# A change to a kernel

A Trainium2 kernel in raw Bass. Each change is traced through the code before it is run; then its result is given, and at the end why.

## The inputs

From the reference program:

~~~python
D_MODEL = 1024
BATCH = 1
SEQ = 1024
DEPTH = 1
PLE_DIM = 256
MLA_HEADS = 8
QK_NOPE = 64
QK_ROPE = 32
V_HEAD = 64
Q_LORA = 384
KV_LORA = 256
ROPE_THETA = 10000.0
Q_BLOCK = 128
SSM_WIDTH = 512
SSM_GROUP = 16
SSM_GROUPS = SSM_WIDTH // SSM_GROUP
SSM_STATE = 64
DT_MIN = 1e-3
DT_MAX = 1e-1
D_FF = 2816
LN_EPS = 1e-5
RMS_EPS = 1e-6
ALPHA = (2.0 * DEPTH) ** 0.25
BETA = (8.0 * DEPTH) ** -0.25
MLA_WIDTH = MLA_HEADS * V_HEAD
SPLIT_POINTS = (Q_LORA,
                Q_LORA + KV_LORA,
                Q_LORA + KV_LORA + QK_ROPE,
                Q_LORA + KV_LORA + QK_ROPE + SSM_WIDTH,
                Q_LORA + KV_LORA + QK_ROPE + SSM_WIDTH + D_MODEL)
IN_COLS = Q_LORA + KV_LORA + QK_ROPE + SSM_WIDTH + 2 * D_MODEL
_first_inputs = first_inputs
_narrow_inputs = first_inputs
CTX_LEN = 256
GRID_W = 64
N_MIXERS = 4
BRANCH_W = D_MODEL // 2
MIX_W = N_MIXERS * BRANCH_W
HEAD_DIM = 64
N_HEADS_A = BRANCH_W // HEAD_DIM
A_CONV = 4
RG_C = 8.0
B_CONV = 3
def setup_inputs(seed=0):
    out = dict(first_inputs(seed))
    for name, value in second_inputs(seed + 1).items():
        if name != "x":
            out[name + "_2"] = value
    return out
def setup_inputs(seed=0):
    import zlib
    import numpy as np
    out = dict(_drawn_inputs(seed))
    spreads = {}
    factors = {'ctx_2': 64.0,
     'c_ctx_2': 64.0,
     'mod_b_2': 8.0,
     'norm_g_2': 8.0,
     'a_wr_2': 64.0,
     'a_br_2': 64.0,
     'a_wi_2': 52.696,
     'a_bi_2': 64.0,
     'a_lam_2': 40.088,
     'b_conv_2': 3.737,
     'c_conv_2': 25.252,
     'c_ln_g_2': 200.0,
     'c_ln_b_2': 200.0,
     'c_pw_2': 7.765,
     'c_pw_b_2': 200.0,
     'd_w_2': 4.682,
     'd_b_2': 200.0,
     'd_scale_2': 31.169,
     'a_conv_2': 8.0}
    for name, (base, spread) in spreads.items():
        noise = np.random.default_rng([zlib.crc32(name.encode()), seed]).standard_normal(out[name].shape)
        drawn = base * np.exp(spread * noise) if base else spread * noise
        out[name] = __import__('jax').numpy.asarray(drawn.astype(out[name].dtype))
    for name, factor in factors.items():
        out[name] = (out[name] * factor).astype(out[name].dtype)
    return out
~~~

## The kernel

This version passes the check below. Parts that the changes do not touch are left out, as marked.

~~~python
import itertools
import numpy as np
import concourse.bass as bass
from concourse import mybir
from concourse.alu_op_type import AluOpType as ALU
F32 = mybir.dt.float32
F32R = mybir.dt.float32r
I32 = mybir.dt.int32
ACT = mybir.ActivationFunctionType
AX = mybir.AxisListType
ALPHA = 2.0 ** 0.25
LN_EPS = 1e-5
# ... lines 13 to 52 left out
    def inc(self, *event):
        self.n += self.step
        self.at[event] = self.n
        return self.sem, self.step
# ... lines 57 to 63 left out
    def wait_ge(self, *events):
        for sem, value in events:
            if value > self.seen.get(sem.name, 0):
                self.seen[sem.name] = value
                self.do.wait_ge(sem, value)
class Silent:
    def wait_ge(self, *a, **k):
        return self
# ... lines 72 to 76 left out
        self.n, self.at, self.ends, self.slot, self.before = n, 0, {}, {}, {}
# ... lines 78 to 92 left out
class Form:
    def __init__(self, kind, loads, piece):
        self.kind, self.loads, self.piece = kind, loads, piece
        self.places, self.before, self.raws = (), [], []
    def column(self):
        return 512 * (self.places[0] % 2) if self.kind != "split" else 0
    def slot(self):
        return self.places[0] // 2
def lay_out(entries):
    forms, order, at, lying, base = [], [0, 1, 2, 3, 4], 0, {}, None
    ring, turn = (), 0
    for u, (kind, zone, loads, piece) in enumerate(entries):
        f = Form(kind, loads, piece)
        forms.append(f)
        if kind == "raw":
# ... lines 108 to 125 left out
        else:
            done = {k: max(lying[2 * k], lying[2 * k + 1]) for k in base[:3]}
            k = base[3 + piece] if piece < 2 else sorted(done, key=done.get)[0]
# ... lines 129 to 136 left out
        f.before = sorted({lying[p] for p in f.places if p in lying})
# ... lines 138 to 140 left out
    for u, f in enumerate(forms):
        for n in f.loads if f.kind not in ("s2", "s4") else ():
# ... lines 143 to 155 left out
    assert list(slots) == sorted(slots)
    for u, f in enumerate(forms):
        f.raws = [ends[earlier[n]] for n in f.loads if n in earlier and forms[ends[earlier[n]]].kind == "raw"]
    return forms, slots, earlier, ends
class Units:
# ... lines 161 to 166 left out
    def next_half(self):
        while self.halved < self.limit:
# ... lines 169 to 172 left out
            if f.kind not in ("raw", "hold"):
# ... lines 174 to 182 left out
def build(nc, t, plan):
    base = -(-nc.sbuf_base // 64) * 64
    forms, raw_slots, raw_earlier, raw_ends = lay_out(plan)
# ... lines 186 to 192 left out
    ve = signal("vector_done", 1)
    po = signal("pool_done", 1)
    w_hi = signal("weight_hi_done", 1)
    w_lo = signal("weight_lo_done", 1)
# ... lines 197 to 202 left out
    PS = nc.alloc_psum_tensor("PS", [128, 8, 512], F32)
# ... lines 204 to 206 left out
    S2T, S4T = at("S2T", 172, [128, 512], F32), at("S4T", 174, [128, 512], F32)
# ... lines 208 to 235 left out
    S = at("S", 56, [128, 32, 2, 128], F32)
# ... lines 237 to 264 left out
    OTS = at("OTS", 88, [128, 2, 4, 1024], F32R)
    GA = at("GA", 56, [128, 8, 1024], F32)
    GYB = at("GYB", 120, [128, 8, 1024], F32)
    MH = at("MH", 56, [128, 8, 1024], F32R)
    ML = at("ML", 152, [128, 8, 1024], F32R)
    XA = at("XA", 88, [128, 8, 1024], F32)
    HSf = at("HSf", 152, [128, NHS, 2, 1024], F32)
    SQ = [at(f"SQ{k}", 154 + 4 * k, [128, 512], F32) for k in range(8)]
    GW = at("GW", 188.0625, [128, 5, 128], F32)
    HX = at("HX", 184, [128, 2, 512], F32)
    VA = at("VA", 56, [128, 1030], F32)
    XC = [at(f"XC{n}", 60.25 + 4 * n, [128, 1024], F32) for n in range(2)]
    RG = at("RG", 68.25, [128, 1024], F32)
    GG = at("GG", 72.25, [128, 1024], F32)
    YY = at("YY", 76.25, [128, 1024], F32)
    UU = at("UU", 80.25, [128, 1054], F32)
    CV = at("CV", 152, [128, 4, 1024], F32)
    CVH, CVL = at("CVH", 168, [128, 4, 1024], F32R), at("CVL", 152, [128, 4, 1024], F32R)
    PB = at("PB", 168, [128, 1026], F32)
    DV = at("DV", 172.03125, [128, 1024], F32)
    D = [at(f"D{j}", 176.03125 + 6 * j, [128, 1536], F32) for j in range(2)]
    CNT = at("CNT", 206, [128, 4, 80], F32)
    RW = at("RW", 168, [128, 6, 1024], F32)
    ZC = at("ZC", 60, [128, 4, 1024], F32)
    AC = at("AC", 152, [128, 2, 4, 1024], F32R)
    ACf = at("ACf", 152, [128, 2, 4, 1024], F32)
    CHI, CLO = CVS[:, :, 0:2], CVS[:, :, 2:4]
    cvec, STAT, GL = COLB[:, 0:16].rearrange("p (k v) -> p k v", v=2), COLB[:, 32:64], COLB[:, 64:96]
    GC = COLB[:, 96:136].rearrange("p (a k) -> p a k", k=8)
    HST = COLB[:, 136:152].rearrange("p (c n) -> p c n", n=2)
    AB = COLB[:, 152:184]
    MC = COLB[:, 184:312].rearrange("p (g a b) -> p g a b", a=2, b=2)
    EPS, DB = {LN_EPS: COLB[:, 312:313], RMS_EPS: COLB[:, 313:314]}, COLB[:, 314:318]
    SHIFT, SC_, GATE = (MOD[:, 8 * j:8 * j + 8, :] for j in range(3))
    DX, DL = scratch("DX", (128, 8, 1024)), scratch("DL", (128, 6, 1024))
    DCZ, DKM = scratch("DCZ", (4, 2, 128, 2, 4, 128)), scratch("DKM", (128, 32, 128))
    DO = scratch("DO", (128, 2, 1024))
    DGA, DGB, DGY = (scratch(name, (8, 128, 1024)) for name in ("DGA", "DGB", "DGY"))
    DX2, DC = scratch("DX2", (128, 8, 1024)), scratch("DC", (16, 128, 1024))
    sum_at, sum_free, sum_old = {}, {}, {}
    s2_before, s4_before = [], []
    for u, f in enumerate(forms):
        if f.kind == "s2":
            pieces = {forms[v].piece: v for v in range(u - 12, u + 12) if forms[v].kind == "cols" and forms[v].loads == (f.loads[0],)}
            sum_at[min(u, pieces[1])] = f.loads
            sum_free[f.loads[0]] = [pieces[0], *s2_before, *s4_before]
            sum_old[f.loads[0]] = [mm("wo", 2, 1)] if u > len(forms) // 2 else []
            s2_before = [u]
        elif f.kind == "s4":
            s4_before = [u]
    banks, tmps, misc = Ring(7), Ring(NTMP), Ring(2)
    T1 = {}
    for name, u in zip(("ln1", "ln3"), [u for u, f in enumerate(forms) if f.kind == "hold"]):
        a, b = 4 * forms[u].places[0], 4 * forms[u].places[2]
        T1[name] = (u, at(f"T1h_{name}", a, [128, 4, 512], F32R), at(f"T1l_{name}", b, [128, 4, 512], F32R),
                    at(f"T1f_{name}", b, [128, 4, 512], F32))
    def col(name, j=0, n=1):
        o = t["coloff"][name] + j
        return COL[:, o:o + n]
    def blk(u, c, w=128):
        k, o = forms[u].slot(), forms[u].column() + c
        return WS[:, k, 0, o:o + w], WS[:, k, 1, o:o + w]
    def tile_in(n, c=0, w=1024):
        return RAW[:, raw_slots[n], c:c + w] if raw_slots[n] < 3 else RAWX[:, c:c + w]
    def raw(u, c=0, w=1024):
        return tile_in(forms[u].loads[0], c, w)
    def width(u):
        return 1024 if forms[u].kind == "split" else 512
    def source(u):
        f = forms[u]
        if f.kind == "s2":
            return S2T[:]
        if f.kind == "s4":
            return S4T[:]
        if f.kind == "split":
            return tile_in(f.loads[0])
        return tile_in(f.loads[f.kind == "s1"], 512 * f.piece, 512)
    def landed(n):
        return dma(f"unit{raw_slots[n]}")(n)
    def loaded(u):
# ... lines 345 to 351 stand in the diff
                "m3": lambda r, k: XS[:, r, 4 + k, half(1)], "m7": lambda r, k: XS[:, r, k, half(1)],
                "m6": lambda r, k: T2[:, r, k], "m4": lambda r, k: T4[:, r, k], "m5": lambda r, k: t1[1 + r][:, k]}
    def m_done(name, what, n):
        return {"m1": (ac, name, "u1", n), "m2": (ve, name, "c11", n), "m6": (ve, name, "u2", n), "m7": (ve, name, "u3", n),
                "m5": (ve, name, "c22", n), "m4": (ve, name, "c21", n), "m3": (ve, name, "c12", n)}[what]
    def bank(*use):
        return PS[:, banks.slot.get(use, 0), :]
    def tmp(*use):
        return TMP[:, tmps.slot.get(use, 0), :]
    def xs_pair(k, h):
        return XS[:, 0, k, half(h)], XS[:, 1, k, half(h)]
    def ab_row(k, h):
        return RW[:, k, half(h)] if k < 6 else XSf[:, 1, k, half(h)]
    def mh_pair(k, h):
        return MH[:, k, half(h)], ML[:, k, half(h)]
    def squares(name, k, h):
        if name == "ln4":
            return SQ[k][:]
        return XSf[:, 0, k, half(h)]
    def var_bank(name, h):
        return bank(name, "var", h) if name in LNS else bank("sq", name, h)
    def out_part(p):
        return slice(0, 512) if p == 0 else slice(256 + 256 * p, 512 + 256 * p)
    def held_part(p):
        return HELD[:, 0, :] if p == 0 else HELD[:, 1, 256 * p - 256:256 * p]
    def stat(n):
        return [STAT[:, 8 * (n % 4) + j:8 * (n % 4) + j + 1] for j in range(4)]
    def z_part(g8, par):
        return Z[:, g8].rearrange("p s (g c) -> p g s c", c=16)[:, par:par + 7:2]
    def weight(n):
        return TMP[:, 4, 128 * (n % 4):128 * (n % 4) + 128]
    def heads_out(m):
        return OTB[:, m] if m < 2 else OT[:, m % 2]
    def values_bank(b, i):
        return PS[:, misc.slot.get(("hv", b, i), 0) if b else 4 + i, :]
    def hs_free(name, f):
        if f < 2:
            return [mm("wo", 2, 1)] if name == "ln3" else []
        if f < 20:
            return [mm(name, "dn", f // 2 - 1, 7, 1)]
        return [mm(name, "m6", 21)]
    def old_rows(name):
        return [mm("wo", 2, 1)] if name == "ln3" else []
    def stored(*use):
        return dma(f"cat{tmps.slot.get(use, 0)}")("cat", *use)
    y_, sn_, hf_ = (scr[:, j, :] for j in (9, 11, 12))
    sine_in = {}
    def pes(k, h):
        return HS[:, 2 * k + h, 0, 0:512], HS[:, 2 * k + h, 1, 0:512]
    def va_free(ct):
        return [ve("xc", 0, ct - 1), ve("xc", 1, ct - 1)] if ct else [dma("spill40")("x2"), ve("hy", 1, 1)]
    def dv_free(ct):
        return [mm("dw", ct - 1, 1)] if ct else [mm("sq", "h", 1, 7), mm("pp", 3, 1)]
    def spilled():
        return [dma(f"spill4{q}")("x2") for q in range(4)] + [ve("hy", 7, 1)]
    def cat_use(row, h):
        name = ("za", "zb", "cp", "zd")[row // 4]
        return name, row % 4, h
    def cat_in(row, h):
        return stored(*cat_use(row, h))
    def tensor(e):
        d, w, side = e.do, Units(forms), iter(())
        def hook():
            next(side, None)
        def flush():
            for _ in side:
                pass
        def mms(items):
            for out, l, r, first, last in items:
                done = d.matmul(out, l, r, start=first, stop=last)
            return done
        def trs(items):
            for out, x, idn in items:
                done = d.transpose(out, x, idn)
            return done
        def release(u):
            w.left.add(u)
            mm.same("unit", u)
        def product8(u, h, use, tag, pair=xs_pair, beside=False, within=False):
            if h == 1 and not beside:
                flush()
            e.wait_ge(w_hi(u), w_lo(u), *banks.free(use))
# ... lines 434 to 441 left out
        def product(u, c, n, x_hi, x_lo, h, use, *ready):
            e.wait_ge(w_hi(u), w_lo(u), *banks.free(use), *ready)
# ... lines 444 to 489 left out
        def mod_unit(n):
# ... lines 491 to 495 left out
            e.wait_ge(w_hi(us[1]), w_lo(us[1]), ac("cvs"), ve("cvs"))
# ... lines 497 to 500 left out
        def ffn(name, tag, with_mod):
# ... lines 502 to 519 left out
            def m_step(what, n):
                u, use = w.take(), (name, what, n)
                banks.take(use, m_done(*use))
                e.wait_ge(w_hi(u), w_lo(u), *banks.free(use))
# ... lines 524 to 530 left out
            def down_one(g, m, h, parts):
# ... lines 532 to 534 left out
                for u, _ in parts:
                    e.wait_ge(w_hi(u), w_lo(u))
# ... lines 537 to 572 left out
        def latents():
            us = {i: w.take() for i in (1, 2, 0, 3, 4, 5)}
            for n, (i, h) in enumerate(LATENTS):
# ... lines 576 to 579 left out
                e.wait_ge(w_hi(us[i]), w_lo(us[i]), *banks.free(use))
# ... lines 581 to 592 left out
        def u_rows():
            us = [w.take() for _ in range(4)]
            for p in range(2):
# ... lines 596 to 598 left out
                for j, u in enumerate(us):
                    e.wait_ge(w_hi(u), w_lo(u))
# ... lines 601 to 708 left out
        def z_turn(m):
            for s4 in range(2):
                use = ("zt", m, s4)
                banks.take(use, ((ac, ve)[s4], *use))
                e.wait_ge(ac("gelu", m, 1), *banks.free(use))
                trs([(bank(*use)[:, 128 * j:128 * j + 128], Z[:, m, 4 * s4 + j, :], ident[:])
# ... lines 715 to 719 left out
        def gate_products():
            parts = state_inputs()
            for i in range(16):
# ... lines 723 to 726 left out
                for h in range(2):
                    use = (("ga", "gb")[i % 2], i // 2, h)
                    banks.take(use, (ac, *use))
                    e.wait_ge(w_hi(u), w_lo(u), *banks.free(use))
# ... lines 731 to 769 left out
        def attention():
# ... lines 771 to 775 left out
            def head_q(hd, h):
# ... lines 777 to 779 left out
                for k in range(3):
                    j = 3 * hd + k
                    u = uq[j // 8]
                    e.wait_ge(w_hi(u), w_lo(u))
# ... lines 784 to 788 left out
            def pair_k(p, h):
# ... lines 790 to 792 left out
                e.wait_ge(w_hi(uk), w_lo(uk), ac("ckv", 1), ve("ckv", 1), *misc.free(use))
# ... lines 794 to 796 left out
            def heads_v(b, i):
                use = ("hv", b, i)
                e.wait_ge(w_hi(uv), w_lo(uv), ac("ckv", 1), ve("ckv", 1))
# ... lines 800 to 829 left out
            def values(j):
                hd, p, use = j // 4, j % 2, ("val", j)
                m = misc.take(use, (ve, "ot", j))
                out, items = PS[:, m, 0:256], []
                for n in range(8):
                    v = VH[:, n, hd % 4]
                    both = (out, v.rearrange("p a d -> p (a d)"), PT[:, p, 0, n, :], n == 0, n == 7)
                    rest = (out[0:64], v[:, 0], PT[:, p, 1, n, :], False, False)
                    items += [rest, both] if n == 7 else [both, rest]
                sums = PS[0:64, m, 256:512]
                e.wait_ge(ve("wt", 2 * j + 1), *misc.free(use))
                mms([(sums[:, 128 * q:128 * q + 128], ones[:, 0:64], weight(2 * j + q), True, True) for q in range(2)])
                e.wait_ge(ac("pt", 2 * j + 1, 1), ve("pt", 2 * j + 1, 1), ve("vh", hd // 4, 3))
                mms(items).then_inc(*mm.inc(*use))
# ... lines 844 to 851 left out
            for n in range(67):
# ... lines 853 to 857 left out
                if n >= 4 and n % 2 == 0:
                    values((n - 4) // 2)
# ... lines 860 to 901 left out
        def embed():
# ... lines 903 to 905 left out
            for n, (m, h) in enumerate(EMBED):
# ... lines 907 to 917 left out
                e.wait_ge(w_hi(up_), w_lo(up_), ve("pes", 1, h), *banks.free(use2))
# ... lines 919 to 938 left out
        def first_planes():
# ... lines 940 to 942 left out
            for h in range(2):
                if h:
                    banks.skip()
                for i, (u, (name, sig, end)) in enumerate(zip(us, names)):
                    use = (name, 0, h)
                    banks.take(use, (sig, end, 0, h))
                    e.wait_ge(w_hi(u), w_lo(u), *banks.free(use))
# ... lines 950 to 999 left out
        def outputs():
# ... lines 1001 to 1043 left out
            for m in range(4, 8):
# ... lines 1045 to 1048 left out
                e.wait_ge(w_hi(u), w_lo(u), *banks.free(use))
# ... lines 1050 to 1059 left out
            for p in (1, 2):
                for m in range(4):
                    use, u = ("co", m, 1, p), us[m // 2]
                    banks.take(use, (ve, *use))
                    e.wait_ge(w_hi(u), w_lo(u), *banks.free(use))
# ... lines 1065 to 1100 left out
    def scalar(e):
# ... lines 1102 to 1156 left out
        def ffn(name, with_mod):
            nonlocal side
            t1, t1h, _, t1f = T1[name]
            def silu(fi, h):
                use1 = (name, "s1", fi, h)
# ... lines 1162 to 1164 left out
            def high(fi, h):
                use2 = (name, "s2", fi, h)
# ... lines 1167 to 1169 left out
            def u_out(n):
# ... lines 1171 to 1173 left out
                act(tmp(*use), bank(name, "m1", n), ACT.Copy).then_inc(*ac.inc(name, "u1", n))
# ... lines 1175 to 1832 left out
            for j in range(2):
                release(w.take())
            for k in range(4):
                e.wait_ge(dma("rows2")("rows"))
                act(XS[:, 0, k, :], XSf[:, 1, k, :], ACT.Copy).then_inc(*ac.inc("cr", k))
            for j in range(2):
                release(w.take())
            def square(m, p, *added, cols=None):
                use = ("sq", "out", p, m)
                tmps.take(use, added)
                c = cols or out_part(p)
                out = tmp(*use)[:, 0:c.stop - c.start]
                e.wait_ge(*([ve("co", m, 1, p)] if p and m < 4 else [ve("co", m, 1 if p else 0)]), *tmps.free(use))
                act(out, X[:, m, c], ACT.Square).then_inc(*ac.inc(*use))
                if p == 2 and m == 1:
                    root("out", 1, 1024, RMS_EPS, mm("sq", "out", 1, 7), width=256)
                e.wait_ge(ac(*use))
                act(X[:, m, c], X[:, m, c], ACT.Copy, scale=col("final_g", m)).then_inc(*ac.inc("fg", m, p))
            us = [w.take() for _ in range(4)]
            for m in range(8):
                square(m, 0, ve, "sqs", max(m, 1), 0)
                if m in (1, 3):
                    release(us[m // 2])
            for m in range(4, 8):
                square(m, 1, ve, "sqs", max(m, 5) - 4, 1, cols=half(1))
                if m == 4:
                    root("out", 0, 1024, RMS_EPS, mm("sq", "out", 0, 7))
                if m % 2:
                    release(w.take())
                    release(us[m // 2])
            for p in (1, 2):
                for m in range(4):
                    square(m, p, *((ve, "sqs", 4 + m, p) if m < 3 else (mm, "sq", "out", p, 7)))
            root("out", 2, 1024, RMS_EPS, mm("sq", "out", 2, 7), width=256)
        for h in range(2):
            for k in range(8):
                if k % 4 == 0:
                    w.limit = 2 * h + k // 4 + 1
                    halves()
                e.wait_ge(dma(f"x{h}{k // 2}")("x"))
                act(XS[:, 0, k, half(h)], X[:, k, half(h)], ACT.Copy).then_inc(*ac.inc("xs", "x", k, h))
        w.limit = len(forms)
        halves()
        e.wait_ge(dma("const")("cols"))
        act(cvec, col("cvec", 0, 16).rearrange("p (k v) -> p k v", v=2), ACT.Silu).then_inc(*ac.inc("cv"))
        e.wait_ge(ac("cv"))
        act(CHI, cvec, ACT.Copy).then_inc(*ac.inc("cvs"))
        ffn("ln1", True)
        latents()
        u_rows()
        gate_products()
        glu()
        context()
        attention()
        attention_rows()
        merge()
        ffn("ln3", False)
        embed()
        mixer()
        outputs()
    def vector(e):
        d, w, side = e.do, Units(forms), iter(())
        x_at = {}
        def tt(out, a, b, op):
            return d.tensor_tensor(out, a, b, op)
        def ts(out, a, s1, s2, op0, op1=None):
            if op1 is None:
                return d.tensor_scalar(out, a, s1, None, op0)
            return d.tensor_scalar(out, a, s1, s2, op0, op1)
        def stt(out, a, s, b, op0, op1):
            return d.scalar_tensor_tensor(out=out, in0=a, scalar=s, in1=b, op0=op0, op1=op1)
        def scan(out, a, b, init):
            return d.tensor_tensor_scan(out, a, b, init, ALU.mult, ALU.add)
        def hook():
            next(side, None)
        def flush():
            for _ in side:
                pass
        def beside_product(h, beside=False):
            if h == 1 and not beside:
# ... lines 1913 to 1933 stand in the diff
                    *w_lo.inc(u))
        def release(*us):
            w.left.update(us)
            halves()
        def low(out, x, x_hi):
            return tt(out, x, x_hi.bitcast(F32), ALU.subtract)
        def rstd(name, h, out, width=512):
            e.wait_ge(ac("rs", name, h))
            d.reciprocal(out[:, 0:width], tmp("rs", name, h)[:, 0:width]).then_inc(*ve.inc("rs", name, h))
        def norm_add(name, i, h, src, ready, held, order=range(8)):
            s, m = HELD[:, h, :], order[i]
            if i == 1:
                e.wait_ge(ready(order[0], h), ready(m, h), held)
                tt(s, src[:, order[0], half(h)], src[:, m, half(h)], ALU.add).then_inc(*ve.inc(name, "sum", 1, h))
            elif i > 1:
                e.wait_ge(ready(m, h), ve(name, "sum", i - 1, h))
                tt(s, s, src[:, m, half(h)], ALU.add).then_inc(*ve.inc(name, "sum", i, h))
        def norm(name, h, src, ready, to_xs=True):
            s = HELD[:, h, :]
            e.wait_ge(mm(name, "mean", h))
            ts(s, bank(name, "mean", h), 1.0 / 1024, None, ALU.mult).then_inc(*ve.inc(name, "mean", h))
            for k in range(8):
                if k == 4:
                    yield
                e.wait_ge(ve(name, "mean", h), ready(k, h))
                tt(X[:, k, half(h)], src[:, k, half(h)], s, ALU.subtract).then_inc(*ve.inc(name, "c", k, h))
            if (name, h) in SUMMED:
                total = squares(name, 0, h)
                for k in range(1, 8):
                    e.wait_ge(ac(name, "sq", 0, h), ac(name, "sq", k, h), *([ve(name, "sqs", k - 1, h)] if k > 1 else ()))
                    tt(total, total, squares(name, k, h), ALU.add).then_inc(*ve.inc(name, "sqs", k, h))
            yield
            e.wait_ge(ve(name, "c", 7, h))
            rstd(name, h, s)
            yield
            def part(k):
                e.wait_ge(ac("xs", name, k, h))
                stt(XS[:, 1, k, half(h)], X[:, k, half(h)], col(name + "_b", k), XS[:, 0, k, half(h)].bitcast(F32),
                    ALU.add, ALU.subtract).then_inc(*ve.inc("xs", name, k, h))
            for k in range(8):
                x = X[:, k, half(h)]
                e.wait_ge(ve("rs", name, h), ac(name, "sq", 7, h))
                scaled = stt(x, x, col(name + "_g", k), s, ALU.mult, ALU.mult)
                if to_xs:
                    scaled.then_inc(*ve.inc(name, "y", k, h))
                    if k % 4:
                        part(k - 1)
                    if k % 4 == 3:
                        part(k)
                else:
                    scaled.then_inc(*ve.inc(name, "y0", k, h))
                x_at[k, h] = (name, "y", k, h)
                if k % 4 == 3:
                    yield
        def mod_turn(m):
            e.wait_ge(mm("mt", m), dma("const")("cols"))
            part = bank("mt", m)[:, 0:16].rearrange("p (a r v) -> p a r v", a=4, r=2)
            out = MOD[:, 4 * m:4 * m + 4, :]
            tt(out, part[:, :, 0], col("mod_b", 4 * m, 4).unsqueeze(2).to_broadcast([128, 4, 2]), ALU.add).then_inc(*ve.inc("mt0", m))
            e.wait_ge(ve("mt0", m))
            tt(out, out, part[:, :, 1], ALU.add).then_inc(*ve.inc("mt", m))
        def ffn(name, tag, with_mod, held):
            nonlocal side
            t1, _, t1l, t1f = T1[name]
            def x_now(k, h):
                return ve(name, "dn", LAST, k, h)
            def times(fi, h):
                use1, use2 = (name, "s1", fi, h), (name, "s2", fi, h)
                e.wait_ge(ac(name, "silu", fi, h), mm(name, "up3", fi, h), *tmps.free(use2))
                stt(tmp(*use2), tmp(*use1), 0.5, bank(name, "up3", fi, h), ALU.mult, ALU.mult).then_inc(*ve.inc(name, "mul", fi, h))
            def low_rows(fi, h, use2):
                e.wait_ge(ac(name, "hs", fi, h), ve(name, "mul", fi, h))
                low(HS[:, hid_slot(fi), 1, half(h)], tmp(*use2), HS[:, hid_slot(fi), 0, half(h)]).then_inc(*ve.inc(name, "hs", fi, h))
            def m_low(n, h):
                low_rows(n, h, (name, "t1" if h == 0 else "t2", n))
            def c11(n):
                x = tmp(name, "t1", n)
                e.wait_ge(ve(name, "u2", n), mm(name, "m2", n))
                tt(x, x, bank(name, "m2", n), ALU.add).then_inc(*ve.inc(name, "c11", n))
            def u2(n):
                use = (name, "t2", n)
                e.wait_ge(mm(name, "m6", n), ac(name, "u1", n), *tmps.free(use))
                tt(tmp(*use), tmp(name, "t1", n), bank(name, "m6", n), ALU.add).then_inc(*ve.inc(name, "u2", n))
            def u3(n):
                use = (name, "t3", n)
                e.wait_ge(mm(name, "m7", n), ve(name, "u2", n), *tmps.free(use))
                tt(tmp(*use), tmp(name, "t2", n), bank(name, "m7", n), ALU.add).then_inc(*ve.inc(name, "u3", n))
            def c22(n):
# ... lines 2022 to 2024 left out
                e.wait_ge(ve(name, "u3", n), *tmps.free(use))
# ... lines 2026 to 2043 left out
            def rows_24():
                for k in range(4):
# ... lines 2046 to 2048 left out
                    tt(out, a, b, ALU.subtract).then_inc(*ve.inc(name, "T2a", k))
                for k in range(4):
                    out, x = T2f[:, 1, k], x_part(k + 4, 1)
                    e.wait_ge(ve(name, "T2a", k))
                    if tag == "x":
                        tt(out, x, out, ALU.subtract).then_inc(*ve.inc(name, "T2f", k))
                    else:
                        stt(out, x, col(tag + "_b", k + 4), out, ALU.add, ALU.subtract).then_inc(*ve.inc(name, "T2f", k))
                for k in range(4):
                    out, x = T4f[:, 1, k], x_part(k + 4, 0)
                    e.wait_ge(ve(name, "T2f", k))
                    if tag == "x":
                        tt(out, x, T2f[:, 1, k], ALU.subtract).then_inc(*ve.inc(name, "T4f", k))
                    else:
                        stt(out, x, col(tag + "_b", k + 4), T2f[:, 1, k], ALU.add, ALU.subtract).then_inc(*ve.inc(name, "T4f", k))
            def rows_13():
                e.wait_ge(mm(name, "up3", 1, 1), *[mm("unit", p) for p in forms[t1].before])
                for k in range(4):
                    a, b = x_part(k, 1), x_part(k, 0)
                    tt(t1f[:, k], a, b, ALU.subtract).then_inc(*ve.inc(name, "T1f", k))
                for k in range(4):
                    a, b, out = x_part(k + 4, 1), x_part(k, 1), XSf[:, 1, k, half(1)]
                    if tag == "x":
                        tt(out, a, b, ALU.subtract).then_inc(*ve.inc(name, "T3f", k))
                    else:
                        e.wait_ge(ve("db"))
                        stt(out, a, DB[:, k:k + 1], b, ALU.add, ALU.subtract).then_inc(*ve.inc(name, "T3f", k))
# ... lines 2076 to 2097 left out
            for fi in (0, 1):
# ... lines 2099 to 2101 left out
                low_rows(fi, 0, (name, "s2", fi, 0))
# ... lines 2103 to 2109 left out
            low_rows(0, 1, (name, "s2", 0, 1))
# ... lines 2111 to 2114 left out
            low_rows(1, 1, (name, "s2", 1, 1))
            release(*us[1])
            late, late_22 = [], []
            for what, n in product_steps(with_mod):
# ... lines 2119 to 2151 left out
                if what == "m7":
                    u3(n)
# ... lines 2154 to 2215 left out
        def powers_of(name, out, src, dg, powers, part, shape, negative=False):
# ... lines 2217 to 2223 left out
            if negative and part:
                stt(out, out, -1.0, tb, ALU.mult, ALU.subtract).then_inc(*ve.inc(name, part, 2))
            else:
                tt(out, out, tb, ALU.add if part else ALU.subtract).then_inc(*ve.inc(name, part, 2))
# ... lines 2228 to 2280 left out
        def ssm_steps():
# ... lines 2282 to 2383 left out
            for out, a, b, op in ((fr, nr, lr, ALU.mult), (f1, ni, li, ALU.mult), (fr, fr, f1, ALU.add),
                                  (fr, fr, dd, ALU.mult), (fi_, ni, lr, ALU.mult), (f1, nr, li, ALU.mult),
                                  (fi_, fi_, f1, ALU.subtract), (fi_, fi_, dd, ALU.mult)):
# ... lines 2387 to 2390 left out
            for dg in (slice(0, 16), slice(16, 32)):
                b0, b1 = BB[:, 0, dg], BB[:, 1, dg]
                r_, i_ = (x[:, dg].unsqueeze(2).to_broadcast([128, 16, 16]) for x in (fr, fi_))
                for out, a, b, op in ((tb[:, 0], b0, r_, ALU.mult), (tb[:, 1], b1, i_, ALU.mult),
                                      (tb[:, 0], tb[:, 0], tb[:, 1], ALU.subtract), (tb[:, 1], b0, i_, ALU.mult),
# ... lines 2396 to 2412 left out
            for j in range(2, 9):
                a, b = (PW[:, 0, j // 2, :], PW[:, 1, j // 2, :]), (PW[:, 0, j - j // 2, :], PW[:, 1, j - j // 2, :])
                for r, (x, y2), op in ((0, (b[0], b[1]), ALU.subtract), (1, (b[1], b[0]), ALU.add)):
# ... lines 2416 to 2546 left out
        def context():
# ... lines 2548 to 2572 left out
            for n in range(2):
# ... lines 2574 to 2578 left out
                stt(KR[n][:], KR[n][:], 2.0, KR[n][:], ALU.subtract, ALU.mult).then_inc(*ve.inc("kv3", n))
# ... lines 2580 to 2727 left out
        def h_rows(h):
            def part(k):
                e.wait_ge(ac("xs", "h", k, h))
                stt(XS[:, 1, k, half(h)], tmp("hp", h, k), SHIFT[:, k, 0:1], XS[:, 0, k, half(h)].bitcast(F32),
                    ALU.add, ALU.subtract).then_inc(*ve.inc("xs", "h", k, h))
# ... lines 2733 to 2804 left out
        def gates(n, ct, beside, convolve):
# ... lines 2806 to 2813 left out
            stt(RG[:], RG[:], 2.0, RG[:], ALU.subtract, ALU.mult).then_inc(*ve.inc("gv3", ct, n))
            e.wait_ge(ac("gsq", ct, n), ve("g1", ct, n))
            tt(GG[:], GG[:], RG[:], ALU.mult).then_inc(*ve.inc("gb_", ct, n))
        def pool_rows(ct):
# ... lines 2818 to 2820 left out
            for q in range(ct):
                s, lo_ = 1 << q, 1 - (2 << q)
                if q:
                    e.wait_ge(ve("pr", ct, q - 1), *[po("pad", ct, j) for j in range(min(ct, 2))])
# ... lines 2825 to 2832 left out
            e.wait_ge(*([ve("pr", ct, ct - 1), po("pad", ct, 0)] if ct else [ac("dv", 0, 1)]))
# ... lines 2834 to 2841 left out
        def pool_columns(ct):
# ... lines 2843 to 2863 left out
            tt(DV[:], me[:, 0:1024], DV[:], ALU.subtract).then_inc(*ve.inc("pl", ct))
# ... lines 2865 to 2969 left out
        def c_norm():
# ... lines 2971 to 2973 left out
            def center(h):
                for k in range(4):
                    x = CV[:, k, half(h)]
                    e.wait_ge(ve("cm", h))
                    tt(x, x, HELD[:, h, :], ALU.subtract).then_inc(*ve.inc("cc", h, k))
# ... lines 2979 to 3056 left out
                e.wait_ge(ac("sq", "out", p, m), before)
                tt(s, s, x, ALU.add).then_inc(*ve.inc("sqs", i, p))
            def add_first(p, m):
                e.wait_ge(ve("cy", min(p, 1), 3), ac("sq", "out", p, m), ac("sq", "out", p, m + 1))
                tt(HELD[:, p, :], tmp("sq", "out", p, m), tmp("sq", "out", p, m + 1), ALU.add).then_inc(*ve.inc("sqs", 1, p))
            def scale_out(p, g):
                a, b = FINISH[p][g]
                x, r = X[:, a:b, out_part(p)], held_part(p)
                e.wait_ge(ve("rs", "out", p), ac("fg", b - 1, 1 if a > 3 and p else p))
                tt(x, x, r.unsqueeze(1).to_broadcast([128, b - a, r.shape[-1]]), ALU.mult).then_inc(*ve.inc("fin", p, g))
            us = [w.take() for _ in range(4)]
            for m in range(8):
                gated_add(("co", m, 0))
                if m in (1, 3):
                    release(us[m // 2])
                if m == 2:
                    add_first(0, 0)
                elif m > 2:
                    add_square(m - 1, 0, m - 1, ve("sqs", m - 2, 0), HELD[:, 0, :])
            add_square(7, 0, 7, ve("sqs", 6, 0), HELD[:, 0, :])
            for m in range(4, 8):
                gated_add(("co", m, 1))
                if m == 4:
                    rstd("out", 0, HELD[:, 0, :])
                    scale_out(0, 0)
                elif m == 6:
                    add_first(1, 4)
                elif m == 7:
                    add_square(2, 1, 6, ve("sqs", 1, 1), HELD[:, 1, :])
                if m > 4:
                    scale_out(0, m - 4)
                if m % 2:
                    release(w.take())
                    release(us[m // 2])
            add_square(3, 1, 7, ve("sqs", 2, 1), HELD[:, 1, :])
            ve.same("sqs", 3, 2)
            for p in (1, 2):
                for m in range(4):
                    x = X[:, m, out_part(p)]
                    e.wait_ge(mm("co", m, 1, p), ve("do", m, 1))
                    stt(x, bank("co", m, 1, p)[:, 0:256], GATE[:, m, 0:1], x, ALU.mult, ALU.add).then_inc(*ve.inc("co", m, 1, p))
                    if m:
                        add_square(3 + m, p, m - 1, ve("sqs", 2 + m, p), held_part(p))
                    if p == 2 and m == 1:
                        rstd("out", 1, held_part(1), width=256)
            for p in (1, 2):
                if p == 2:
                    rstd("out", 2, held_part(2), width=256)
                for g in range(4):
                    scale_out(p, g)
        d.memset(ones[:], 1.0).then_inc(*ve.inc("ones"))
        d.memset(EPS[LN_EPS], LN_EPS).then_inc(*ve.inc("eps0"))
        d.memset(EPS[RMS_EPS], RMS_EPS).then_inc(*ve.inc("eps"))
        for h in range(2):
            for k in range(8):
                if k % 4 == 0:
                    w.limit = 2 * h + k // 4 + 1
                    halves()
                e.wait_ge(ac("xs", "x", k, h), dma(f"x{h}{k // 2}")("x"))
                low(XS[:, 1, k, half(h)], X[:, k, half(h)], XS[:, 0, k, half(h)]).then_inc(*ve.inc("xs", "x", k, h))
        w.limit = len(forms)
        halves()
        e.wait_ge(ac("cvs"))
        low(CLO, cvec, CHI).then_inc(*ve.inc("cvs"))
        e.wait_ge(dma("const")("cols"))
        ts(AB, col("ln1_b", 0, 32), ALPHA, None, ALU.mult).then_inc(*ve.inc("ab"))
        tt(DB, col("ln2_b", 4, 4), col("ln2_b", 0, 4), ALU.subtract).then_inc(*ve.inc("db"))
        ffn("ln1", "x", True, lambda h: mm("mt", 4 + h))
        latents()
        gate_us = u_rows()
        ssm_scan(gate_us)
        state_outputs(gate_us)
        glu()
        context()
        attention()
        attention_rows()
        merge()
        ffn("ln3", "ln2", False, lambda h: ve("ln2", "y", 7, h))
        embed()
        mixer()
# ... lines 3137 to 3142 stand in the diff
            if ct > 1:
                d.memset(D[1][:, 0:320], 0.0).then_inc(*po.inc("pad", ct, 1))
    def sync(e):
        d = e.do
        at_unit = 0
        def loads(to):
            nonlocal at_unit
            for n in range(at_unit, to):
# ... lines 3151 to 3156 stand in the diff
            at_unit = to
        def x_load(h, q):
            d.dma_start(X[:, 2 * q:2 * q + 2, half(h)], t["xT"].rearrange("k p n -> p k n")[:, 2 * q:2 * q + 2, half(h)]).then_inc(
                *dma(f"x{h}{q}").inc("x"))
        def store_cat(row, h, done):
            use = cat_use(row, h)
            e.wait_ge(done)
            d.dma_start(DC[row, :, half(h)], tmp(*use)).then_inc(*dma(f"cat{tmps.slot.get(use, 0)}").inc("cat", *use))
        def store_rows(dst, use):
            _, m, h = use
            d.dma_start(dst[m, :, half(h)], tmp(*use)).then_inc(*dma(f"cat{tmps.slot.get(use, 0)}").inc("cat", *use))
        def store_gate(i, h):
            use = (("ga", "gb")[i % 2], i // 2, h)
            e.wait_ge(ac(*use))
            store_rows((DGA, DGB)[i % 2], use)
        def store_powers(c):
            e.wait_ge(ve("ca", c))
            for d_ in range(2):
                d.dma_start(DCZ[c, d_].rearrange("p r g (q c) -> p r g q c", c=16),
                            CA[(c + 1) % 2][:, d_, :, :, 1 - d_:9 - d_, :]).then_inc(*dma(f"ca{c % 2}").inc("st", c, d_))
        def store_taps(c):
            e.wait_ge(ve("tpd", c))
            for s_i in range(8):
                d.dma_start(DKM[16 * s_i:16 * s_i + 16, 8 * c:8 * c + 8, :],
                            TP[c % 2][:, :, 16 * (7 - s_i):16 * (7 - s_i) + 128]).then_inc(*dma(f"kmd{c % 2}").inc("st", c, s_i))
        def load_powers(g8):
            e.wait_ge(dma(f"ca{g8 % 2}")("st", g8, 1))
            for d_ in range(2):
                d.dma_start(CZ[g8][d_][:], DCZ[g8, d_]).then_inc(*dma(f"cz{g8}").inc("cz", d_))
        def load_gate(m):
            e.wait_ge(stored("gb", m, 0), stored("gb", m, 1))
            d.dma_start(GBR[:, m % 2, :], DGB[m]).then_inc(*dma(f"gbr{m % 2}").inc(m))
        def load_latent(i):
            d.dma_start(LR[i][:], DL[:, i, :]).then_inc(*dma(f"lr{i}").inc("lr"))
        def load_weighted(m):
            e.wait_ge(stored("yb", m, 0), stored("yb", m, 1))
            d.dma_start(GYB[:, m, :], DGY[m]).then_inc(*dma(f"gyb{m}").inc("gyb"))
        def x_back(k):
            d.dma_start(X[:, k, :], DX2[:, k, :]).then_inc(*dma(f"x2{k}").inc("x"))
        x_load(0, 0)
        loads(2)
        for q in range(1, 4):
            x_load(0, q)
        loads(3)
        for q in range(4):
            x_load(1, q)
        d.dma_start(ident[:], t["ident"]).then_inc(*dma("const").inc("ident"))
        d.dma_start(COL[:], t["cols"]).then_inc(*dma("const").inc("cols"))
        loads(98)
        e.wait_ge(mm("ln1", "dn", LAST, 7, 1))
        d.dma_start(LAM[:], t["lam"]).then_inc(*dma("ssm").inc("lam"))
        d.dma_start(BB[:], t["ssm_b"]).then_inc(*dma("ssm").inc("bb"))
        d.dma_start(DM[:], t["ssm_d"]).then_inc(*dma("d").inc("d"))
        d.dma_start(CIN[:], t["ssm_c"]).then_inc(*dma("cin").inc("cin"))
        e.wait_ge(ac("x1", 7, 0))
        d.dma_start(DX[:, :, half(0)], X[:, :, half(0)]).then_inc(*dma("spill_x").inc("first"))
        loads(100)
        e.wait_ge(ac("x1", 7, 1))
        d.dma_start(DX[:, :, half(1)], X[:, :, half(1)]).then_inc(*dma("spill_x").inc("x"))
        loads(101)
        e.wait_ge(ve("lat", "kv", 1, 1), ac("lat", 0, 0), ac("lat", 0, 1))
        d.dma_start(DL[:, 0:3, :], LAT[:, 0:3, :]).then_inc(*dma("lat").inc("kv"))
        loads(103)
        e.wait_ge(ve("lat", "q", 2, 1))
        d.dma_start(DL[:, 3:6, :], LAT[:, 3:6, :]).then_inc(*dma("lat").inc("q"))
        loads(104)
        store_powers(0)
        store_powers(1)
        loads(108)
        store_taps(0)
        store_gate(0, 0)
        store_powers(2)
        store_gate(0, 1)
        store_taps(1)
        store_powers(3)
        store_gate(1, 0)
        store_taps(2)
        store_gate(1, 1)
        store_taps(3)
        loads(109)
# ... lines 3237 to 3352 left out
    engines = (tensor, vector, scalar, gpsimd, sync)
    for count in range(2):
        for program in engines:
            program(Queue(Silent()))
        for s in signals.values():
# ... lines 3358 to 3361 left out
    for s in signals.values():
# ... lines 3363 to 3388 left out
def ffn_units(w1, w3, w2, mod):
    u1, u3, b2 = by_m(w1), by_m(w3), blocks(w2)
    loads, forms = [], []
# ... lines 3392 to 3397 left out
    for f in range(2):
        for u in (u1[f], u3[f]):
            forms.append(("split", "first", (load(u),), 0))
    n1, n3 = {2: load(u1[2])}, {}
    forms.append(("cols", "ahead", (n1[2],), 0))
    forms.append(("cols", "ahead", (n1[2],), 1))
    for what, n in product_steps(bool(mod)):
        if what in ("m2", "m6") and n not in n3:
            n3[n] = load(u3[n])
        if what == "m1":
            n1[n] = load(u1[n])
# ... lines 3409 to 3413 left out
        elif what == "m7":
            forms.append(("s3", "turning", (n1[n], n3[n]), 0))
        elif what == "m5":
            forms.append(("s1", "turning", (n1[n], n3[n]), 0))
        elif what in ("m6", "m3"):
            forms.append(("s2" if what == "m6" else "s4", "turning", (n1[n], n3[n]), 0))
# ... lines 3420 to 3430 left out
def pack(i):
# ... lines 3432 to 3511 left out
    cols[:, :at] = np.concatenate(list(c.values()), axis=1)
# ... lines 3513 to 3526 left out
    for a, kind in w:
        n = len(tiles)
        if isinstance(kind, list):
            tiles += a
            entries += [(k, zone, tuple(n + i for i in loads), piece) for k, zone, loads, piece in kind]
        else:
            tiles.append(a)
            entries.append((kind, "ring", (n,), 0))
# ... lines 3535 to 3550 left out
def kernel(**inputs):
# ... lines 3552 to 3556 left out
    t = {n[3:]: nc.dram_tensor(n, a.shape, F32, kind="ExternalInput").ap() for n, a in arrays.items()}
    t["out"] = nc.dram_tensor("out_xT", (8, 128, 1024), F32, kind="ExternalOutput").ap()
# ... lines 3559 to 3562 left out
~~~

## The check

Each version is built for the chip and then run in the instruction-level simulator with its race detector on. The run must end, and the outputs must be finite and agree with the reference within bounds. A version can fail by a data race, a semaphore race, a deadlock, NaN or inf, wrong values, a read of memory that it has not written, or a refusal by the build. The simulator fills memory that was never written with NaN and refuses most reads of bytes that still belong to an earlier tile.

## Change 1, to the kernel above

~~~diff
--- before.py
+++ after.py
@@ -345,7 +345,7 @@
         return [landed(n) for n in forms[u].loads]
     def summed(u):
         f = forms[u]
-        return [ve(f.kind, *f.loads)] if f.kind in ("s1", "s2", "s3", "s4") else []
+        return [po(f.kind, *f.loads)] if f.kind in ("s1", "s2", "s3", "s4") else []
     def t_rows(name):
         t1 = T1[name]
         return {"m1": lambda r, k: XS[:, r, k, half(0)], "m2": lambda r, k: XS[:, r, 4 + k, half(0)],
@@ -1913,21 +1913,9 @@
                 flush()
             else:
                 hook()
-        def sums(u1, u3):
-            a11, a12 = (tile_in(u1, 512 * i, 512) for i in range(2))
-            a21, a22 = (tile_in(u3, 512 * i, 512) for i in range(2))
-            e.wait_ge(landed(u1), landed(u3), *[w_lo(u) for u in sum_free[u1]], *sum_old[u1])
-            tt(a11, a11, a21, ALU.subtract).then_inc(*ve.inc("s3", u1, u3))
-            e.wait_ge(ve("s3", u1, u3))
-            tt(S2T[:], a22, a11, ALU.subtract).then_inc(*ve.inc("s2", u1, u3))
-            tt(a21, a21, a22, ALU.add).then_inc(*ve.inc("s1", u1, u3))
-            e.wait_ge(ve("s2", u1, u3))
-            tt(S4T[:], a12, S2T[:], ALU.subtract).then_inc(*ve.inc("s4", u1, u3))
         def halves():
             while (u := w.next_half()) is not None:
                 f = forms[u]
-                if u in sum_at:
-                    sums(*sum_at[u])
                 k, o = f.slot(), f.column()
                 e.wait_ge(w_hi(u))
                 tt(WS[:, k, 1, o:o + width(u)], source(u), WS[:, k, 0, o:o + width(u)].bitcast(F32), ALU.subtract).then_inc(
@@ -3137,6 +3125,18 @@
         outputs()
     def gpsimd(e):
         d = e.do
+        def sums(u1, u3):
+            a11, a12 = (tile_in(u1, 512 * i, 512) for i in range(2))
+            a21, a22 = (tile_in(u3, 512 * i, 512) for i in range(2))
+            e.wait_ge(landed(u1), landed(u3), *[w_lo(u) for u in sum_free[u1]], *sum_old[u1])
+            d.tensor_tensor(a11, a11, a21, op=ALU.subtract).then_inc(*po.inc("s3", u1, u3))
+            e.wait_ge(po("s3", u1, u3))
+            d.tensor_tensor(S2T[:], a22, a11, op=ALU.subtract).then_inc(*po.inc("s2", u1, u3))
+            d.tensor_tensor(a21, a21, a22, op=ALU.add).then_inc(*po.inc("s1", u1, u3))
+            e.wait_ge(po("s2", u1, u3))
+            d.tensor_tensor(S4T[:], a12, S2T[:], op=ALU.subtract).then_inc(*po.inc("s4", u1, u3))
+        for u in sorted(sum_at):
+            sums(*sum_at[u])
         for ct in range(1, 4):
             e.wait_ge(ve("pl", ct - 1))
             d.memset(D[0][:, 0:448], 0.0).then_inc(*po.inc("pad", ct, 0))
@@ -3151,6 +3151,7 @@
                 if n in raw_earlier:
                     u = raw_ends[raw_earlier[n]]
                     e.wait_ge(mm("unit", u) if forms[u].kind == "raw" else w_lo(u))
+                    e.wait_ge(*[po("s4", *p) for p in sum_at.values() if raw_earlier[n] in p])
                 if raw_slots[n] == 3 and n > 100:
                     e.wait_ge(mm("wo", 2, 1))
                 d.dma_start(tile_in(n), t["W"][n]).then_inc(*dma(f"unit{raw_slots[n]}").inc(n))
~~~

### Trace

1. The hunks in order.
- Hunk 1: `summed` returns `po(f.kind, *f.loads)` in place of `ve(...)`, for kinds s1 to s4.
- Hunk 2: `sums` leaves `vector`, with its call in `halves`. It touches raw tiles of u1 and u3, `S2T` (172 to 174 KiB), `S4T` (174 to 176 KiB) and `ve`.
- Hunk 3: `gpsimd` gains `sums` with four `tensor_tensor` instructions that raise `po`, run for every key of `sorted(sum_at)` ahead of the pad memsets.
- Hunk 4: `loads` in `sync` gains a wait on `po("s4", *p)` for a pair whose tile is being replaced.

2. Names and counts. `po.inc("s3", u1, u3)` makes event ("s3", u1, u3). `summed` asks for `po("s3", *f.loads)`, and s units are built with loads `(n1[n], n3[n])`, the tuple stored by `sum_at[...] = f.loads`. The keys match for all four kinds and for hunk 4. With step 1, the first pair gives s3=1, s2=2, s1=3, s4=4; the second gives 5 to 8; the pads follow the last pair. The programs run with `Silent` queues first, so the scalar's forward reference is of the kind that `tensor` already makes to `ve`.

3. Legality. All operands are fp32-size SBUF tiles on 128 partitions; none is in PSUM, which the Trainium skill puts out of GpSimd's reach. `op=ALU.subtract` and `add` are ordinary elementwise work there. Each partition is read and written by the same Q7 core, so the cross-core stale read does not arise, and the two dependent steps wait anyway.

4. Arithmetic. a11 becomes A11-A21; `S2T` becomes A22-(A11-A21); a21 becomes A21+A22; `S4T` becomes A12-S2. These are the same operands in the same order as the removed block. Does the in-place write of a21 overtake the read of a21 by s3? `e.wait_ge(po("s3", u1, u3))` stands before it. Does s4 read `S2T` early? `e.wait_ge(po("s2", u1, u3))` closes that. Between them s1 may raise `po` to 3 while the wait asks for 2. The increments come from one in-order engine, and the pads already have this form: two increments with a wait on the first.

5. Waits lost with the removed block. `vector` gave program order: sums, then the low half of s units. Now the low half waits only on `w_hi(u)`. Is the Pool write ordered before that read? `w_hi(u)` is raised by the scalar side, whose wait on `summed(u)` lies in omitted lines. The vector already relies on the same chain for DMA arrival: its `halves` has no `landed` wait for an ordinary unit, only `w_hi(u)`. `summed` has no use in the printed vector lines, so it evidently feeds the high half.

6. Overwrite of raw data still in use. a11 is overwritten by s3; its plain reader is the cols unit of piece 0. `sum_free[f.loads[0]] = [pieces[0], *s2_before, *s4_before]` makes Pool wait for that unit's low half, which itself waits for the high half. Piece 1 reads a12, never written by sums. Overwriting `S2T` and `S4T` waits for the low halves of the previous s2 and s4 units.

7. Reload of tiles. Formerly the low half of the last s1 or s3 unit followed all four sums on the vector. Now s1 may be halved while Pool is still on s4 reading a12. Can the DMA overwrite a12? Lines near 141 skip s2 and s4 when the loads are walked, so `w_lo(u)` alone might not cover it. The added `po("s4", *p)` does: it follows all four instructions on Pool, s2's read of a22 included.

8. Semaphore of the raw slots. Pool waits on `landed(u1)`, for instance 16 times the slot's load count. Could a later load also satisfy it? The later load waits on `po("s4", ...)`, which follows Pool's wait, so the increments are ordered.

9. Deadlock. Pool's first work is sums; the pads come last, and printed `gpsimd` has no other work. The first trip waits for two loads and the low half of a cols unit, none of which needs a pad. A middle trip needs earlier s2 and s4 low halves. In the old vector order those waits lay inside the vector's own queue and had to name earlier units, otherwise the vector would have blocked itself. The new dependence therefore goes backwards in unit order. Hunk 4 makes sync wait for sums that the old `w_lo` end already implied. The mixer's `po("pad", ...)` waits now ask for a value past all sums, which finish within ln3. No cycle appears.

10. Running ahead. Pool may reach the ln3 pairs early. `ML` at 152 KiB covers 172 to 176. `sum_old` holds `mm("wo", 2, 1)` for units in the second half, the same event that guards `HS` rows in `hs_free` for ln3. That closes the entry into ln3.

11. Leaving a pair: can something overwrite `S2T` while Pool's s4 still reads it? Within an ffn, `hs_free` for f of 20 and 21 waits for `mm(name, "m6", 21)`. That follows s2's low half but not Pool's s4 for pair 21. With slots of 8 KiB from 152 (if `HS` shares `HSf`'s base), slot 2's low rows lie at 172 to 176. Whether `hid_slot(20)` is that slot, and whether the low half of s4 for pair 21 precedes that write on the vector, stands in omitted lines. If it precedes, `w_hi` of the s4 unit, behind `po("s4")`, orders it. If `hid_slot(20)` is that slot, the old code needed such an order for `S4T`'s own readers before the h=1 row. This stays open, without evidence of a failure.

12. Weighing. Names, values, tile reuse and slot reuse are closed by printed lines. The riskiest new access is Pool's last read of a12, a22 and `S2T`: the added `po("s4", *p)` closes the tiles, and the `w_lo` waits in `sum_free` close the next `S2T` write. The residual possibility is a data race at pair 21. The forecast is that the version passes.

Verdict before the run: it passes the check (chance of passing: 80 in 100).

### Result

The version passed the check. It also gave the right result on a Trainium2 chip.

## Why change 1 passed

A near version failed with a data race:

~~~text
RaceCondition: Single-core race (core 0)
WRITE(RAWX_51) without proper synchronization with prior op READ(RAWX_51) which is Pool instruction #9, but this WRITE is only synchronized with Pool instructions through #8. The current op is SDMA packets on HWDGE queue of SP (qSPDynamicHW) engines 0,1,2,3,4,5,6,7,8,9,10,11,12,13,14,15 (#20 on engine 0).
Prior Instruction I-29624 :  PL TensorTensor wait:S[pool_done]>=2 out=[dt.float32@S4T_53_set:[[512, 128], [1, 512]]] in=[dt.float32@RAWX_51_set+512:[[1024, 128], [1, 512]], dt.float32@S2T_52_set:[[512, 128], [1, 512]]] op=AluOpType.subtract  update:S[pool_done]++1
[cut]
~~~

From that version to this one:

~~~diff
--- before.py
+++ after.py
@@ -3152,4 +3152,5 @@
                     u = raw_ends[raw_earlier[n]]
                     e.wait_ge(mm("unit", u) if forms[u].kind == "raw" else w_lo(u))
+                    e.wait_ge(*[po("s4", *p) for p in sum_at.values() if raw_earlier[n] in p])
                 if raw_slots[n] == 3 and n > 100:
                     e.wait_ge(mm("wo", 2, 1))
~~~

The place most open to breakage is the reload of a raw tile by `sync` while Pool still reads it for the last sum, `S4T = a12 - S2T`.

In the old order all four sums stood on the vector queue ahead of the low halves that read them. So the wait `w_lo(u)` before `d.dma_start(tile_in(n), ...)` covered the s4 read as well. On Pool, s1 is raised before s4. A low half of an s1 or s3 unit can therefore finish before s4 has read a12, and `w_lo(u)` no longer covers that read.

The added `e.wait_ge(*[po("s4", *p) for p in sum_at.values() if raw_earlier[n] in p])` holds the load until s4 has completed.

The near version differs by that line alone. Its message names the pair: Pool instruction #9, subtract, reading `RAWX_51` at offset 512 (a12) with `S2T_52` and writing `S4T_53`, against a DMA write of `RAWX_51` from SP's queue. The write is ordered only through Pool #8, which matches the s1 add just before s4.

The rule comes from the code and the message: a wait covers only the instruction it names and what that one is ordered after. Pool's `pool_done` count covers s4 only from s4's own value.

The trace in hindsight. Step 7 decided it: it saw that `w_lo(u)` alone might miss Pool's read of a12 and named the added `po("s4", *p)` wait; the near version's message shows that pair.

Step 5 rests on omitted scalar lines ("evidently feeds the high half"), and step 9 argues from unit order without the full queues. Step 11 left a possible race at pair 21 open because `hid_slot` and the unit order are not printed; the pass settles that for the simulator, and the chip run gave the right result.

To carry over. When work that reads a buffer moves to another engine, list the buffer's later overwriters and check that each waits on the last moved read itself or on something ordered after it, since a wait on a consumer of an earlier result no longer covers it.
